# A change to a kernel

A Trainium2 kernel in raw Bass. Each change is traced through the code before it is run; then its result is given, and at the end why.

## The inputs

From the reference program:

~~~python
D_MODEL = 2048
BATCH = 1
SEQ = 256
DEPTH = 1
CHUNK = 64
D_MIX = D_MODEL
D_CONV = D_MIX // 2
D_MLSTM = D_MIX - D_CONV
CONV_K = 3
M_HEADS = 8
M_HEAD_DIM = D_MLSTM // M_HEADS
D_IN = 3 * D_CONV + 4 * D_MLSTM + 2 * M_HEADS
PEER_HEADS = 8
N_KEYS = 128
N_EXPERTS = N_KEYS * N_KEYS
PEER_TOPK = 16
PEER_QDIM = 256
PEER_HALF = PEER_QDIM // 2
PEER_BLOCK = 128
ALPHA = (2 * DEPTH) ** 0.25
BETA = (8 * DEPTH) ** -0.25
LN_EPS = 1e-5
Q_BLOCK = 128
D_MIX_2 = D_MODEL
HGRN_WIDTH = D_MIX_2 // 2
HGRN_DK = 128
HGRN_HEADS = HGRN_WIDTH // HGRN_DK
HGRN_DV = HGRN_WIDTH // HGRN_HEADS
FOX_WIDTH = D_MIX_2 - HGRN_WIDTH
FOX_HEAD_DIM = 128
FOX_HEADS = FOX_WIDTH // FOX_HEAD_DIM
D_FF = ((8 * D_MODEL // 3 + 255) // 256) * 256
CONV_WIDTH = 3
EPS = 1e-6
FOX_GATE_BIAS_OFFSET = 2.0
IN_SIZES = (HGRN_HEADS * HGRN_DK, HGRN_HEADS * HGRN_DK, HGRN_WIDTH, HGRN_WIDTH,
            FOX_WIDTH, FOX_WIDTH, FOX_WIDTH, FOX_HEADS)
D_IN_2 = sum(IN_SIZES)
def setup_inputs(seed=0):
    out = dict(first_inputs(seed))
    for name, value in second_inputs(seed + 1).items():
        if name != "x":
            out[name + "_2"] = value
    return out
def setup_inputs(seed=0):
    import zlib
    import numpy as np
    out = dict(_drawn_inputs(seed))
    spreads = {}
    factors = {'ln_in_b': 2.806,
     'conv_b': 8.0,
     'mh_norm_g': 4.107,
     'ln1_b': 3.117,
     'ln2_b': 3.267,
     'norm1_gain_2': 2.834,
     'hgrn_norm_gain_2': 7.79,
     'fox_gate_bias_2': 3.011,
     'norm2_gain_2': 11.127,
     'ffn_conv_b_2': 31.701,
     'final_norm_gain_2': 21.442}
    for name, (base, spread) in spreads.items():
        noise = np.random.default_rng([zlib.crc32(name.encode()), seed]).standard_normal(out[name].shape)
        drawn = base * np.exp(spread * noise) if base else spread * noise
        out[name] = __import__('jax').numpy.asarray(drawn.astype(out[name].dtype))
    for name, factor in factors.items():
        out[name] = (out[name] * factor).astype(out[name].dtype)
    return out
~~~

## The kernel

This version passes the check below. Parts that the changes do not touch are left out, as marked.

~~~python
from contextlib import ExitStack
import concourse.bass as bass
from concourse import mybir
F32 = mybir.dt.float32
F32R = mybir.dt.float32r
I32 = mybir.dt.int32
U32 = mybir.dt.uint32
ALU = mybir.AluOpType
ACT = mybir.ActivationFunctionType
AX = mybir.AxisListType.X
ds = bass.ds
P = 128
T = 256
TB = T // P
D = 2048
DC = D // P
W = 512
UC = 4
UNITS = DC // UC
# ... lines 20 to 22 left out
CHUNK = 64
# ... lines 24 to 41 left out
S_IN, S_OUT, S_IN2, S_OUT2, S_FF, S_DOWN = 0, 14, 18, 32, 36, 58
# ... lines 43 to 72 left out
def build(nc, inp, out, ctx):
    def sem(name):
        return ctx.enter_context(nc.semaphore(name))
    class S:
# ... lines 77 to 80 left out
        xa_ready = sem("xa_ready")
# ... lines 82 to 96 left out
        xt_ps = sem("xt_ps")
        xt_hi = sem("xt_hi")
        xt_lo = sem("xt_lo")
# ... lines 100 to 126 left out
        m_turn = sem("m_turn")
# ... lines 128 to 207 left out
    wh = [at(f"wh{k}", 32 + 8 * k, [UC, W], F32R) for k in range(2)]
    wl = [at(f"wl{k}", 48 + 8 * k, [UC, W], F32R) for k in range(2)]
    wq_early = [at(f"wq_early{k}", kb, [UC, W]) for k, kb in enumerate((32, 48, 40, 56, 80, 88))]
    XHL = at("XHL", 64, [DC, 2, T], F32R)
    XH, XL = XHL[:, :, 0, :], XHL[:, :, 1, :]
# ... lines 213 to 226 left out
    SM = 137.25
# ... lines 228 to 235 left out
    gbc = at("gbc", SM + 0.96875, [2 * DC])
# ... lines 237 to 247 left out
    XA = at("XA", PH + 9, [2, 4, T])
# ... lines 249 to 350 left out
    PS = ctx.enter_context(nc.psum_tensor("PS", [P, 8, 512], F32))
    raw_full = [sem(f"raw_full{k}") for k in range(UNITS)]
    hi_full = [sem(f"hi_full{k}") for k in range(2)]
    lo_full = [sem(f"lo_full{k}") for k in range(2)]
    w_free = [sem(f"w_free{k}") for k in range(2)]
# ... lines 356 to 387 left out
    def load_unit(sp, s, u, src):
        if not (isinstance(s, int) and s == 0):
            sp.wait_ge(lo_full[u % 2], (s - 1) * 2 + u // 2 + 1)
        sp.dma_start(raw[u][:], src).then_inc(raw_full[u], 16)
    def split_hi(act, s, u):
        act.wait_ge(raw_full[u], (s + 1) * 16)
        if not (isinstance(s, int) and s == 0 and u < 2):
            act.wait_ge(w_free[u % 2], s * 2 + u // 2)
        act.copy(wh[u % 2][:], raw[u][:]).then_inc(hi_full[u % 2], 1)
    def split_lo(dve, s, u):
        dve.wait_ge(hi_full[u % 2], s * 2 + u // 2 + 1)
        dve.tensor_tensor(wl[u % 2][:], raw[u][:], wh[u % 2][:].bitcast(F32),
                          ALU.subtract).then_inc(lo_full[u % 2], 1)
# ... lines 401 to 404 left out
    def split_hi_held(act, s, u):
        act.wait_ge(raw_full[u], (s + 1) * 16)
        if u in (0, 3):
            act.wait_ge(w_free[u % 2], s * 2)
        act.copy(held_hi(u)[:], raw[u][:]).then_inc(hi_full[u % 2], 1)
    def split_lo_held(dve, s, u):
        dve.wait_ge(hi_full[u % 2], s * 2 + u // 2 + 1)
        dve.tensor_tensor(held_lo(u)[:], raw[u][:], held_hi(u)[:].bitcast(F32),
                          ALU.subtract).then_inc(lo_full[u % 2], 1)
    def slab_ready(eng, s):
        eng.wait_ge(w_free[1], s * 2 + 2)
# ... lines 416 to 418 left out
    def near_hi(act, s):
        act.wait_ge(raw_full[2], (s + 1) * 16)
        act.copy(near[0][:], raw[2][:]).then_inc(hi_full[0], 1)
    def near_lo(dve, s):
        dve.wait_ge(hi_full[0], s * 2 + 2)
        dve.tensor_tensor(near[1][:], raw[2][:], near[0][:].bitcast(F32), ALU.subtract).then_inc(lo_full[0], 1)
# ... lines 425 to 440 left out
    def cm_out(buf):
        return PS[:, 2 * buf:2 * buf + 2, :].rearrange("p b (t n) -> p (b t) n", n=T)
# ... lines 443 to 450 left out
    def pe_wide_slab(pe, half, buf):
        pe.wait_ge(evac[buf], half)
        for u in range(UNITS):
            pe.wait_ge(lo_full[u % 2], half * 4 + buf * 2 + u // 2 + 1)
            wide_unit(pe, u, buf).then_inc(w_free[u % 2], 1)
# ... lines 456 to 467 left out
    def pe_slab(pe, half, buf, cm, events=None, slab=None, x_in=None, mix=None):
        if not (isinstance(half, int) and half == 0):
            pe.wait_ge(evac[buf], half)
        for u in range(UNITS):
            pe.wait_ge(lo_full[u % 2], half * 4 + buf * 2 + u // 2 + 1)
            if x_in:
                pe.wait_ge(x_in[0], x_in[1] + u * x_in[2])
            mm_unit(pe, u, buf, cm, mix, out_first[mix] if mix is not None and x_in and u == 0 else None).then_inc(w_free[u % 2], 1)
            for f in (events or {}).get((slab, u), ()):
                f()
    def mm_unit(pe, u, buf, cm, mix=None, parts=None):
        k = u % 2
        if cm:
            o = cm_out(buf)
            for t in range(4):
                for c in range(UC):
# ... lines 484 to 486 left out
                    pe.matmul(o[:, t, :], wh[k][:, c, x], XH[:, d, :], start=first, stop=False,
                              skip_group_check=True)
                    pe.matmul(o[:, t, :], wh[k][:, c, x], XL[:, d, :], start=False, stop=False,
                              skip_group_check=True)
                    m = pe.matmul(o[:, t, :], wl[k][:, c, x], XH[:, d, :], start=False,
                                  stop=d == DC - 1, skip_group_check=True)
# ... lines 493 to 496 left out
    def mm_tokens(pe, u, buf, tb, order=None, mix=None, parts=None):
        hi, lo = parts or ((held_hi(u), held_lo(u)) if order else (wh[u % 2], wl[u % 2]))
        xh, xl = mixed[mix] if mix is not None and u == 0 else (XH, XL)
# ... lines 500 to 502 left out
        for c in range(UC):
            d = u * UC + c
            pe.matmul(o[:, tb, :], xh[:, d, y], hi[:, c, :], start=u == order[0] and c == 0, stop=False,
                      skip_group_check=True)
            pe.matmul(o[:, tb, :], xh[:, d, y], lo[:, c, :], start=False, stop=False,
                      skip_group_check=True)
            m = pe.matmul(o[:, tb, :], xl[:, d, y], hi[:, c, :], start=False,
                          stop=u == order[-1] and c == UC - 1, skip_group_check=True)
        return m
    def near_tokens(pe, u, buf, tb, hi, lo, first, last):
        o = tm_out(buf)
        y = slice(tb * P, tb * P + P)
        for c in range(UC):
            d = u * UC + c
            pe.matmul(o[:, tb, :], XH[:, d, y], hi[:, c, :], start=first and c == 0, stop=False,
                      skip_group_check=True)
            pe.matmul(o[:, tb, :], XH[:, d, y], lo[:, c, :], start=False, stop=False, skip_group_check=True)
            m = pe.matmul(o[:, tb, :], XL[:, d, y], hi[:, c, :], start=False, stop=last and c == UC - 1,
                          skip_group_check=True)
        return m
    def whole_tokens(pe, u, buf, tb, first, last):
        for c in range(UC):
            m = pe.matmul(tm_out(buf)[:, tb, :], XV[tb][u][:, c, :], raw[u][:, c, :], start=first and c == 0,
                          stop=last and c == UC - 1, skip_group_check=True)
# ... lines 527 to 531 left out
    def x_wide(d):
        return PS[:, d // 2, (d % 2) * T:(d % 2) * T + T]
# ... lines 534 to 539 left out
    def x_hi(act, n, g0=0, g1=8):
        for g in range(g0, g1):
            act.wait_ge(S.xt_ps, 8 * n + g + 1)
            act.copy(x_part(XH, g), x_bank(n, g)).then_inc(S.xt_hi, 1)
    def x_lo(dve, n, g0=0, g1=8):
        for g in range(g0, g1):
            dve.wait_ge(S.xt_hi, 8 * n + g + 1)
            dve.tensor_tensor(x_part(XL, g), x_bank(n, g), x_part(XH, g).bitcast(F32),
                              ALU.subtract).then_inc(S.xt_lo, 1)
    SCORES = [(0, 1), (0, 1), (1, 1), (1, 1), (2, 2), (2, 2), (4, 2), (4, 2), (6, 2), (6, 2)]
    def mix_group(n, g, k):
        return mixed[n][k][:] if g == 0 else (XH, XL)[k][:, 4 * g:4 * g + 4, :]
    def mix_hi(act, n, g):
        act.copy(mix_group(n, g, 0), MIX[:, 4 * g:4 * g + 4, :]).then_inc(S.mix_hi, 1)
# ... lines 554 to 557 left out
    def out_hi(act, n, s):
        act.wait_ge(raw_full[0], (s + 1) * 16)
        act.copy(out_first[n][0][:], raw[0][:]).then_inc(hi_full[0], 1)
    def out_lo(dve, n, s):
        dve.wait_ge(hi_full[0], s * 2 + 1)
        dve.tensor_tensor(out_first[n][1][:], raw[0][:], out_first[n][0][:].bitcast(F32),
                          ALU.subtract).then_inc(lo_full[0], 1)
# ... lines 565 to 568 left out
    def _(sp):
# ... lines 570 to 576 left out
        sp.dma_start(GB[0:DC, :], inp["ln_in_g"].rearrange("(c p) -> c p", p=P)).then_inc(S.gb_in, 16)
        sp.dma_start(GB[DC:2 * DC, :], inp["ln_in_b"].rearrange("(c p) -> c p", p=P)).then_inc(S.gb_in, 16)
# ... lines 579 to 608 left out
        stream(S_OUT, w_view(inp["w_out"]), 0, 2)
# ... lines 610 to 615 left out
        stream(S_OUT + 2, w_view(inp["w_out"]), 2 * W, 2)
        wq = w_view(inp["peer_wq"])
        for u in range(UNITS):
            c = (u % 2) * 2 * UC
            sp.wait_ge(lo_full[u % 2], (S_IN2 - 1) * 2 + u // 2 + 1)
            sp.dma_start(narrow(raw[u]), wq[:, c:c + 2 * UC, (u // 2) * 2 * P:(u // 2 + 1) * 2 * P]).then_inc(raw_whole[u], 16)
        for j in range(1, 4):
            for u in range(UNITS):
                if j == 1:
                    sp.wait_ge(w_free[u // 2], S_IN2 * 2)
# ... lines 626 to 650 left out
        for u in range(UNITS):
            sp.wait_ge(lo_full[u % 2], (S_IN2 + 1) * 2 + 2)
# ... lines 653 to 688 left out
    def _(pool):
# ... lines 690 to 729 left out
        def last_row(k):
            if k < RING:
                wait_alone(pool, S.dot_done, LAST * TOPK + max(TOPK - RING + k, VCOPY) + 1, S.pool_passed)
            elif k < 2 * RING:
                wait_alone(pool, lo_full[1], 2 * S_IN2 + 1, S.pool_passed)
# ... lines 735 to 769 left out
    @block.scalar
    def _(act):
        link = Chain(act, S.act_chain, S.act_passed)
        def root(n, x):
            act.wait_ge(S.square_ready, n + 1)
            act.activation(x, x, ACT.Sqrt).then_inc(S.root_ready, 1)
        def centre_x():
            act.wait_ge(S.shift_ready, 1)
            for q in range(4):
                y = slice(q * W, q * W + W)
                act.activation(RES[:, 0, y], RES[:, 0, y], ACT.Identity, bias=nshift[:],
# ... lines 781 to 794 stand in the diff
        split_hi(act, S_IN, 0)
        act.wait_ge(S.cols_ready, 1)
        first_hi(0)
        split_hi(act, S_IN, 1)
        for u in range(1, UNITS):
            first_hi(u)
        def wg_split():
            act.wait_ge(S.small_in, 80)
            act.wait_ge(S.wg_lo, 1)
            act.copy(wg_hl[:, :, 0:16], wg_raw[:]).then_inc(S.wg_hi, 1)
        def q_out(dst, scale):
            def f(s):
                slab_ready(act, s)
                act.activation(dst[:, 4 * (s % 2):4 * (s % 2) + 4, :], cm_out(s % 2), ACT.Copy,
                               scale=scale).then_inc(evac[s % 2], 1)
            return f
        def v_out(s):
            slab_ready(act, s)
            act.copy(VX[:, :, 4 * (s % 2):4 * (s % 2) + 4, 0:DH],
                     tm_out(s % 2).rearrange("p b (h d) -> p b h d", d=DH)).then_inc(evac[s % 2], 1)
# ... lines 815 to 818 left out
        def gate_log(n, x):
            act.wait_ge(S.gate_abs, n + 1)
            link(act.activation(x, x, ACT.Exp, scale=-1.0))
            act.activation(x, x, ACT.Ln, bias=1.0).then_inc(S.gate_ln, 1)
# ... lines 823 to 825 left out
        def m_head(h):
# ... lines 827 to 829 left out
            if h >= 1:
                act.wait_ge(S.m_num, h)
                act.copy(HN[:, :, h - 1, 0:DH + 1],
                         PS[:, 7, 0:TB * (DH + 1)].rearrange("p (b d) -> p b d", b=TB)).then_inc(S.m_numcp, 1)
        def turned_out(turned, half):
            act.wait_ge(turned, half + 1)
            for tb in range(TB):
                a = act.copy(MIX[:, H + 4 * half:H + 4 * half + 4, tb * P:(tb + 1) * P],
                             PS[:, 6 + tb, :].rearrange("p (h t) -> p h t", t=P))
            a.then_inc(S.mix_y, 1)
        outs = [q_out(QT, 1.0)] * 2 + [q_out(KT, SCALE)] * 2 + [v_out] * 2 + [None] * 6 + [o_out]
        run_slabs(act, split_hi, S_IN, 14, plan(
            [(j, 3, lambda j=j: outs[j](S_IN + j)) for j in range(13) if outs[j]],
            [(1, 0, wg_split), (*slot(GATES1), lambda: gate_log(0, LA1[0:16, :])), (*slot(GATES1 + 2), m_floor)],
            [(*divmod(HEADS1 + 2 * h, UNITS), lambda h=h: m_head(h)) for h in range(H + 1)],
            [(11, 0, lambda: root(2, hr[:])), (12, 0, lambda: root(3, hr[:]))],
            [(13, 1, lambda: out_hi(act, 0, S_OUT)), (13, 2, lambda: turned_out(S.m_turn, 0))]))
        act.wait_ge(S.conv_done, 2)
        mix_hi(act, 0, 0)
        split_hi(act, S_OUT, 1)
        o_out(S_OUT - 1)
        mix_hi(act, 0, 1)
        act.wait_ge(S.mix_y, 1)
        mix_hi(act, 0, 2)
        turned_out(S.m_turn, 1)
        act.wait_ge(S.mix_y, 2)
        mix_hi(act, 0, 3)
        def keys_turned():
            for n in range(4):
                act.wait_ge(S.keyT_ps, n + 1)
                act.copy(KX[:, 4 * n:4 * n + 4, :],
# ... lines 861 to 865 left out
        run_slabs(act, split_hi, S_OUT, 3, plan([(1, 2, bound_exp), (2, 2, keys_turned)]), 1)
        for u in range(1, UNITS):
            split_hi_held(act, S_OUT + 3, u)
        root(4, rstd[:, 0:1])
        def h_out(tb):
            for q in range(4):
                g = 4 * tb + q
                act.wait_ge(S.h_ps, g + 1)
                act.copy(x_part(XF, g), h_bank(g)).then_inc(S.h_turned, 1)
        h_out(0)
        root(5, rstd[:, 1:2])
        def pq_out(j):
            act.wait_ge(q_used, UNITS * (j + 1))
            act.copy(PQ[:, 4 * j:4 * j + 4, :], cm_out(j % 2)).then_inc(q_copied, 1)
        def pq_head():
            act.wait_ge(q_used, UNITS)
            act.wait_ge(S.h_ready, 8)
            act.copy(PQ[:, 2:4, :], cm_out(0)[:, 0:2, :]).then_inc(q_copied, 1)
        def q0_out(tb):
            act.wait_ge(S.q0_ps, 2 * tb + 1)
            act.copy(Q0[:, tb, :], PS[:, 4 + 2 * tb, 0:2 * P]).then_inc(S.q0_copied, 1)
        def q0t_out(tb):
            act.wait_ge(S.q0_ps, 2 * tb + 2)
            act.copy(PQ0[:, :, tb * P:tb * P + P],
                     PS[:, 5 + 2 * tb, 0:2 * P].rearrange("p (c n) -> p c n", n=P)).then_inc(S.q0_copied, 1)
        def scores_out(n):
            h, heads = SCORES[n]
            act.wait_ge(S.score_ps, n + 1)
            act.copy(SC[:, n % TB, h:h + heads, :, :],
                     PS[:, 4 + n % 4, 0:heads * 2 * NKEY].rearrange("p (h c k) -> p h c k", h=heads, c=2)
                     ).then_inc(S.scores_cp, 1)
        def soft(n, par):
            act.wait_ge(S.soft_arg, n + 1)
            act.activation(eexp[:], tops[:], ACT.Exp, bias=nmx[:, 0:1], accum_out=esum[:]).then_inc(S.soft_exp, 1)
# ... lines 900 to 916 left out
        act.activation(adiag[:], ident[:], ACT.Copy, scale=ALPHA).then_inc(S.base_diag, 1)
# ... lines 918 to 926 left out
        def weigh(n, tb, gelu=True, rows=range(TOPK)):
# ... lines 928 to 931 left out
            for k in rows:
                if not (isinstance(n, int) and n == 0):
                    act.wait_ge(S.v_done, (n - 1) * TOPK + k + 1)
                act.activation(diag[:, k, :], ident[:], ACT.Copy, scale=ew[:, tb, k:k + 1]).then_inc(S.diag_ready, 1)
        weigh(0, 0, False)
        weigh(1, 1, False)
        lead(act, split_hi, S_IN2)
# ... lines 939 to 951 left out
        for tb in range(TB):
# ... lines 953 to 957 left out
            for i, q in enumerate(QUARTERS[tb]):
                if tb == 0:
                    act.wait_ge(S.xt_lo, 8 + i + 1)
                else:
                    act.wait_ge(S.xt_ps, 12 + i + 1)
                act.copy(XV[tb][q][:], x_bank(1, 4 * tb + q)).then_inc(S.xv, 1)
            if tb == 1:
                x_hi(act, 1, 4, 8)
        for k in range(2):
            act.wait_ge(S.xv, 8).then_inc(hi_full[k], 2)
        def wf_split():
            act.wait_ge(S.small_in, 96)
            act.wait_ge(S.wf_lo, 1)
            act.copy(wf_hl[:, :, 0:H], wf_raw[:]).then_inc(S.wf_hi, 1)
        def part(x, j):
            return x[:, 4 * j:4 * j + 4, :]
        def f_out(s):
            slab_ready(act, s)
            act.activation(part(G_F, s % 2), cm_out(s % 2), ACT.Sigmoid).then_inc(evac[s % 2], 1)
# ... lines 977 to 985 left out
        def gq_out(s):
            slab_ready(act, s)
            j = s % 2
            act.activation(part(G_Q, j), cm_out(j), ACT.Copy, scale=SCALE).then_inc(evac[j], 1)
            act.wait_ge(S.ke_arg, j + 1)
            act.activation(part(G_E, j), part(G_E, j), ACT.Exp).then_inc(S.expe_ready, 1)
        def nb_exp(j):
            act.wait_ge(S.q_decayed, j + 1)
            act.activation(part(G_K, j), part(G_B, j), ACT.Exp, scale=-1.0).then_inc(S.expnb_ready, 1)
        def fqk_out(dst, scale):
            def f(s):
                slab_ready(act, s)
                act.wait_ge(S.k_decayed, 2)
                act.activation(part(dst, s % 2), cm_out(s % 2), ACT.Copy, scale=scale).then_inc(evac[s % 2], 1)
            return f
        def tm_copy(dst):
            def f(s):
                slab_ready(act, s)
                act.wait_ge(S.nrm_used, 1)
                act.copy(dst[:, :, W * (s % 2):W * (s % 2) + W], tm_out(s % 2)).then_inc(evac[s % 2], 1)
# ... lines 1006 to 1011 left out
        def g_step(n):
            if n < H:
# ... lines 1014 to 1017 left out
                act.copy(KE[0:CHUNK, 0:NCH - 1:2, :], kt[0:CHUNK])
                act.copy(KE[CHUNK:P, 1, :], kt[CHUNK:P, 0, :]).then_inc(S.g_ke, 1)
            if n >= 2:
                act.wait_ge(S.g_o, n - 1)
                act.copy(GO[:, n - 2, :, :], PS[:, 7, 0:T].rearrange("p (b d) -> p b d", b=TB)).then_inc(S.g_ocp, 1)
        def a_step(n):
            if 2 <= n < H + 2:
# ... lines 1025 to 1028 left out
                act.copy(PM2[:, g % 2, :], PS[:, 5, 0:384]).then_inc(S.a_pTcp, 1)
            if n < H:
                e = n % 2
                act.wait_ge(S.a_max, n + 1)
                act.activation(E2[:, e, 0:P], E2[:, e, 0:P], ACT.Exp, bias=nmax[:, e, 0:1],
                               accum_out=psum_[:, e, 0:1])
                act.activation(E2[:, e, P:384], E2[:, e, P:384], ACT.Exp, bias=nmax[:, e, 1:2],
# ... lines 1036 to 1038 left out
        run_slabs(act, split_hi, S_IN2, 14, plan(
            [(j, 3, lambda j=j: outs2[j](S_IN2 + j)) for j in range(13)],
            [(0, 0, lambda: near_hi(act, S_IN2 + 1)), (0, 1, lambda: split_hi(act, S_IN2 + 1, 3))],
# ... lines 1042 to 1048 left out
            [(13, 1, lambda: out_hi(act, 1, S_OUT2)), (13, 2, lambda: turned_out(S.g_turn, 0))]), done=8)
        act.wait_ge(S.mix_a, 4)
        mix_hi(act, 1, 0)
        split_hi(act, S_OUT2, 1)
# ... lines 1053 to 1057 left out
        turned_out(S.g_turn, 1)
        act.wait_ge(S.mix_y, 4)
        mix_hi(act, 1, 3)
        run_slabs(act, split_hi, S_OUT2, 3, {}, 1)
# ... lines 1062 to 1064 left out
        split_hi(act, S_FF, 0)
        split_hi(act, S_FF, 1)
# ... lines 1067 to 1069 left out
        def gate_copy(n, s):
            slab_ready(act, s)
            act.copy(FG[:], high_out(0)).then_inc(S.ff_gate, 1)
        def up_copy(n, s):
            slab_ready(act, s)
            act.copy(FU[:], high_out(1)).then_inc(S.ff_value, 1)
# ... lines 1076 to 1078 left out
        def gate_half(n, s):
            split_hi(act, s, 2)
            split_hi(act, s, 3)
            split_hi(act, s + 1, 0)
            split_hi(act, s + 1, 1)
            gate_copy(n, s)
            split_hi(act, s + 1, 2)
            split_hi(act, s + 1, 3)
        def up_half(n, s):
            split_hi(act, s + 2, 0)
            gate_silu(n)
            split_hi(act, s + 2, 1)
# ... lines 1091 to 1095 left out
        def down_hi(j, s, u0=0, u1=UNITS):
            for u in range(u0, u1):
                split_hi(act, s, u)
                act.copy(ah[u % 2][:], FA[:, ds(j * UNITS + u, 1), :].rearrange("p o n -> p (o n)")
# ... lines 1100 to 1107 left out
        for u in range(UNITS):
            split_hi_held(act, S_DOWN + NDOWN - 1, u)
            act.copy(ah_last[u][:], FA[:, (NDOWN - 1) * UNITS + u, :]).then_inc(S.ah_full, 1)
# ... lines 1111 to 1118 left out
        for q in range(2):
            y = slice(q * W, q * W + W)
            act.activation(RES[:, 1, y], RES[:, 1, y], ACT.Copy, scale=rstd[:, 1:2]).then_inc(S.final_act, 1)
    @block.vector
    def _(dve):
        link = Chain(dve, S.dve_chain, S.dve_passed)
        def inverse_root(n, x, src, eps):
            dve.tensor_scalar(x, src, eps, None, ALU.add).then_inc(S.square_ready, 1)
# ... lines 1127 to 1130 left out
        for tb in range(TB):
# ... lines 1132 to 1134 left out
            link(a)
            link(dve.bn_aggr(mv[:, tb, :], stats[:, tb, :, :]))
            inverse_root(tb, rstd[:, tb:tb + 1], mv[:, tb, 1:2], LN_EPS)
            if tb == 0:
                dve.scalar_tensor_tensor(nshift[:], mv[:, 0, 0:1], -1.0, rstd[:, 0:1], ALU.mult,
                                         ALU.mult).then_inc(S.shift_ready, 1)
                dve.wait_ge(S.cols_ps, 1)
                dve.tensor_copy(gbc[:], PS[:, 7, 0:2 * DC]).then_inc(S.cols_ready, 1)
                dve.wait_ge(S.cols_ready, 1)
        for q in range(4):
# ... lines 1145 to 1152 stand in the diff
            dve.wait_ge(S.gain_in, 16)
            link(dve.tensor_tensor(RES[:, tb, :], RES[:, tb, :], GAIN[:], ALU.mult))
# ... lines 1155 to 1165 stand in the diff
        def h_out(s):
            slab_ready(dve, s)
            j = s % 2
            z = ZC[:, 4 * j:4 * j + 4, :]
            link(dve.tensor_tensor(z[:, :, 2:], z[:, :, 2:], cm_out(j), ALU.mult), evac[j])
            for t in range(4 * j, 4 * j + 4):
                dve.tensor_scalar(MIX[:, t, :], ZC[:, t, 2:], cols[:, 0, 16 + t:17 + t], cols[:, 0, 24 + t:25 + t],
                                  ALU.mult, ALU.add)
            for tap in (1, 0):
                link(dve.engine_nop())
                for t in range(4 * j, 4 * j + 4):
                    dve.scalar_tensor_tensor(MIX[:, t, :], ZC[:, t, tap:tap + T],
                                             cols[:, 0, 8 * tap + t:8 * tap + t + 1], MIX[:, t, :],
                                             ALU.mult, ALU.add)
            link(dve.engine_nop())
        def b_out(s):
# ... lines 1182 to 1184 left out
            link(dve.tensor_tensor(m, m, cm_out(j), ALU.mult), evac[j], S.conv_done)
# ... lines 1186 to 1201 left out
        def gate_sigmoid(n, rows, lg, la, ls, bias):
            dve.wait_ge(S.gate_ps, n + 1)
            dve.wait_ge(S.small_in, 80)
            link(dve.tensor_scalar(lg[0:rows, :], PS[0:rows, 6, 0:T], bias[0:rows, :], None, ALU.add))
            link(dve.tensor_copy(la[0:rows, :], PS[32:32 + rows, 6, 0:T]))
            link(dve.tensor_tensor(lg[0:rows, :], lg[0:rows, :], la[0:rows, :], ALU.add))
# ... lines 1208 to 1212 left out
        def m_cumulate():
            dve.wait_ge(S.gates_low, 1)
            link(dve.tensor_copy(LS1[0:H, :], PS[0:H, 7, 0:T]))
            link(dve.tensor_tensor_scan(FS[0:H, :], ones[0:H, :], LS1[0:H, :], 0.0, ALU.mult, ALU.add))
# ... lines 1217 to 1225 left out
        def m_head(h):
# ... lines 1227 to 1229 left out
            dve.tensor_scalar(E1[:, 0:T], PS[:, 5, 0:T], bcol[:, 0, h:h + 1], 0.0, ALU.add, ALU.min)
            dve.tensor_scalar(E1[:, T:384], PS[:, 5, P:T], bcol[:, 1, h:h + 1], 0.0, ALU.add,
# ... lines 1232 to 1261 left out
        def m_gate(half):
            dve.wait_ge(evac[half], 7)
            for tb in range(TB):
                hh = HN[:, tb, 4 * half:4 * half + 4, 0:DH]
                og = OG[:, tb, half * W:(half + 1) * W].rearrange("p (h d) -> p h d", d=DH)
                a = dve.tensor_tensor(hh, hh, og, ALU.mult)
            link(a, S.m_y)
        run_slabs(dve, split_lo, S_IN, 14, plan(
            [(6 + j, 3, lambda j=j: (c_out, h_out, b_out)[j // 2](6 + j)) for j in range(6)],
            [(0, 1, m_clear), (1, 0, wg_split), (1, 1, columns_out)],
            [(3, 2 * tb, lambda tb=tb: residual_gain(tb)) for tb in range(TB)],
            [(3, 2 * tb + 1, lambda tb=tb: residual_bias(tb)) for tb in range(TB)],
            [(*slot(GATES1), lambda: gate_sigmoid(0, 16, LG1, LA1, LS1, bgate)), (*slot(GATES1 + 1), m_cumulate),
             (*slot(GATES1 + 2), m_columns)],
# ... lines 1276 to 1282 stand in the diff
        mix_lo(dve, 0, 1)
        mix_lo(dve, 0, 2)
        mix_lo(dve, 0, 3)
        def res_add(scale):
            def f(s):
                slab_ready(dve, s)
                q = s - (S_OUT if s < S_OUT2 else S_OUT2)
                r = RES[:, :, q * W:(q + 1) * W]
                link(dve.scalar_tensor_tensor(r, r, scale, tm_out(s % 2), ALU.mult, ALU.add), evac[s % 2])
                dve.wait_ge(evac[s % 2], s // 2 + 1)
                for tb in range(TB):
# ... lines 1294 to 1299 left out
        def bound():
            dve.wait_ge(S.lb_exp, 2)
            link(dve.tensor_tensor(lbs[:], lb0[:], lb1[:], ALU.add))
            link(dve.reciprocal(lbs[:], lbs[:]))
            link(dve.tensor_tensor(lb[:], lb0[:], lbs[:], ALU.mult))
            link(dve.tensor_scalar(omlb[:], lb[:], -1.0, 1.0, ALU.mult, ALU.add))
        def first_norm(tb):
# ... lines 1307 to 1311 left out
            link(dve.scalar_tensor_tensor(r, r, ALPHA, tm_out(1)[:, tb, :], ALU.mult, ALU.add),
# ... lines 1313 to 1321 left out
            for q in range(4):
                y = slice(q * W, q * W + W)
                dve.wait_ge(S.h_centred, 4 * tb + q + 1)
                dve.scalar_tensor_tensor(RES[:, tb, y], RES[:, tb, y], rstd[:, tb:tb + 1], BIAS[:, y], ALU.mult,
                                         ALU.add).then_inc(S.h_ready, 1)
        run_slabs(dve, split_lo, S_OUT, 3, plan(each(res_add(ALPHA), S_OUT, 2), [(1, 1, bound_arg), (2, 1, bound)]), 1)
        for u in range(1, UNITS):
            split_lo_held(dve, S_OUT + 3, u)
        res_add(ALPHA)(S_OUT + 2)
# ... lines 1331 to 1352 left out
        def pair_sums():
            link(dve.tensor_copy(bidf[:], bidx[:]))
            link(dve.tensor_tensor(cand[:], bcast(best[:, 0, :].unsqueeze(2), [TOPK, TOPK]),
                                   bcast(best[:, 1, :].unsqueeze(1), [TOPK, TOPK]), ALU.add))
# ... lines 1357 to 1380 left out
        def experts_out(tb):
            link(dve.tensor_reduce(eids[:], hot[:], AX, ALU.add))
            link(dve.scalar_tensor_tensor(eidf[:], eids[:, 0, :], float(NKEY), eids[:, 1, :], ALU.mult, ALU.add))
# ... lines 1384 to 1388 left out
        def dot_rows(n, tb, k0=0, k1=TOPK):
            for k in range(k0, k1):
# ... lines 1391 to 1395 left out
                dve.tensor_tensor_reduce(ub[k % RING][:], ub[k % RING][:], RES[:, tb, :], 1.0, 0.0, ALU.mult,
                                         ALU.add, dots[:, tb, k:k + 1]).then_inc(S.dot_done, 1)
# ... lines 1398 to 1449 left out
        split_lo(dve, S_IN2, 0)
# ... lines 1451 to 1453 left out
        split_lo(dve, S_IN2, 1)
        dot_rows(LAST, 1, TOPK // 2)
        weights(LAST, 1)
        def last_row(k):
# ... lines 1458 to 1460 left out
            else:
                a = dve.scalar_tensor_tensor(RES[:, 1, :], last_buf(k), ew[:, 1, k:k + 1], RES[:, 1, :],
                                             ALU.mult, ALU.add)
# ... lines 1464 to 1467 left out
        def second_norms(tb):
# ... lines 1469 to 1477 left out
            for q, y in enumerate(parts):
                dve.wait_ge(S.z_centred, 4 * tb + q + 1)
                dve.scalar_tensor_tensor(RES[:, tb, y], RES[:, tb, y], r1, BIAS[:, y], ALU.mult,
                                         ALU.add).then_inc(S.z_ready, 1)
            dve.wait_ge(S.z_squared, 4 * tb + 4)
            link(dve.tensor_reduce(m1, msq4[:, tb, :], AX, ALU.add))
            dve.tensor_scalar(r1, m1, 1.0 / D, RMS_EPS, ALU.mult, ALU.add).then_inc(S.square_ready, 1)
# ... lines 1485 to 1502 left out
        for q in range(4):
            r = RES[:, 1, q * W:(q + 1) * W]
            dve.wait_ge(S.acc_done, q + 1)
            dve.tensor_tensor(r, r, PS[:, 4 + q, :], ALU.add).then_inc(S.ffsum, 1)
        dve.wait_ge(S.ffsum, 4)
        dve.wait_ge(*last_sem(15))
        for q in range(4):
            y = slice(q * W, (q + 1) * W)
            dve.scalar_tensor_tensor(RES[:, 1, y], last_buf(15)[:, y], ew[:, 1, 15:16], RES[:, 1, y],
                                     ALU.mult, ALU.add).then_inc(S.last_sum, 1)
# ... lines 1513 to 1519 left out
        dve.wait_ge(S.xt_lo, 16)
# ... lines 1521 to 1531 left out
        def f_fix(j):
            dve.wait_ge(evac[j], S_IN2 // 2 + 2)
            for h in range(4 * j, 4 * j + 4):
                a = dve.tensor_scalar(G_F[:, h, :], G_F[:, h, :], omlb[:, h:h + 1], lb[:, h:h + 1], ALU.mult, ALU.add)
            link(a, S.f_ready)
        def f_cumulate(j):
            dve.wait_ge(S.lnf_ready, j + 1)
            for h in range(4 * j, 4 * j + 4):
                a = dve.tensor_tensor_scan(G_B[:, h, :], smask[:], G_E[:, h, :], 0.0, ALU.mult, ALU.add)
            link(a, S.b_ready)
        def q_fix(j):
# ... lines 1543 to 1545 left out
            last = bc[:, :, CHUNK - 1:CHUNK]
            dve.wait_ge(S.b_ready, j + 1)
            link(dve.tensor_tensor(ec, bcast(last, [4 * NCH, CHUNK]), bc, ALU.subtract), S.ke_arg)
            link(dve.tensor_scalar(G_F[:, hs, :], G_F[:, hs, :], -1.0, 1.0, ALU.mult, ALU.add))
# ... lines 1550 to 1558 left out
        def a_cumulate():
            dve.wait_ge(S.gate_ln, 2)
            link(dve.tensor_tensor_scan(BP2[0:H, :], ones[0:H, :], LS2[0:H, :], 0.0, ALU.mult, ALU.add))
# ... lines 1562 to 1565 left out
        def g_step(n):
            if n >= 1:
# ... lines 1568 to 1573 left out
                for c in (1, 2):
                    link(dve.scalar_tensor_tensor(ST[:, c, :], ST[:, c - 1, :], dcay[:, h, c:c + 1],
                                                  PS[:, 6, c * P:c * P + P], ALU.mult, ALU.add))
# ... lines 1577 to 1582 left out
        def g_stats(tb):
# ... lines 1584 to 1591 left out
            link(dve.tensor_tensor(hr[:], hr[:], hmv[:, :, 1], ALU.add))
# ... lines 1593 to 1605 left out
        def a_step(n):
            if n < H:
# ... lines 1608 to 1611 left out
                for a, tb in ((0, 0), (P, 1), (2 * P, 1)):
                    b = dve.scalar_tensor_tensor(E2[:, e, a:a + P], PS[:, 4, a:a + P], bcol[:, tb, h:h + 1],
                                                 maskneg[:, a:a + P], ALU.add, ALU.add)
# ... lines 1615 to 1626 left out
        run_slabs(dve, split_lo, S_IN2, 14, plan(
            [(0, 0, lambda: near_lo(dve, S_IN2 + 1)), (0, 1, lambda: split_lo(dve, S_IN2 + 1, 3))],
# ... lines 1629 to 1638 left out
            [(13, 1, lambda: g_gate(0)), (13, 1, lambda: out_lo(dve, 1, S_OUT2))]), done=8)
        mix_lo(dve, 1, 0)
        split_lo(dve, S_OUT2, 1)
# ... lines 1642 to 1645 left out
        run_slabs(dve, split_lo, S_OUT2, 3, plan(each(res_add(1.0), S_OUT2, 2)), 1)
# ... lines 1647 to 1649 left out
        def third_norm(tb):
# ... lines 1651 to 1653 left out
            link(dve.tensor_tensor(r, r, tm_out(1)[:, tb, :], ALU.add), *([evac[1]] if tb else []))
# ... lines 1655 to 1657 left out
            link(dve.tensor_tensor(m1, m1, mv[:, tb, 1:2], ALU.add))
# ... lines 1659 to 1665 left out
        split_lo(dve, S_FF, 0)
        split_lo(dve, S_FF, 1)
# ... lines 1668 to 1673 left out
        def gate_centre(n):
            dve.wait_ge(S.ff_gate, n + 1)
            link(dve.tensor_tensor(FG[:], FG[:], low_out(0), ALU.add), evac[0])
            for t in range(4):
                a = dve.tensor_scalar(FY[:, t, :], FG[:, t, :], col((2, 0), n, t), col((2, FC), n, t),
                                      ALU.mult, ALU.add)
            link(a)
        def gate_tap(n, back, place):
            for t in range(4):
                a = dve.scalar_tensor_tensor(FY[:, t, back:], FG[:, t, 0:T - back], col(place, n, t),
                                             FY[:, t, back:], ALU.mult, ALU.add)
            link(a)
        def up_out(n, s):
            dve.wait_ge(S.ff_value, n + 1)
            link(dve.tensor_tensor(FU[:], FU[:], low_out(1), ALU.add), evac[1])
# ... lines 1689 to 1691 left out
        def ff_pair(n, s, first=False):
            if not first:
                split_lo(dve, s, 0)
                split_lo(dve, s, 1)
                up_out(n - 1, s - 1)
            split_lo(dve, s, 2)
            split_lo(dve, s, 3)
            split_lo(dve, s + 1, 0)
            split_lo(dve, s + 1, 1)
            gate_centre(n)
            split_lo(dve, s + 1, 2)
            gate_tap(n, 1, (1, FC))
            split_lo(dve, s + 1, 3)
# ... lines 1705 to 1711 left out
        def down_lo(j, s, u0=0, u1=UNITS):
            for u in range(u0, u1):
                split_lo(dve, s, u)
# ... lines 1715 to 1729 left out
        def last_adds(tb):
            for b in range(4):
                r = RES[:, tb, b * W:(b + 1) * W]
                dve.wait_ge(S.down_done, 4 * tb + b + 1)
                dve.tensor_tensor(r, r, PS[:, 4 * tb + b, :], ALU.add).then_inc(S.summed, 1)
        def last_root(tb):
            r1, m1 = rstd[:, tb:tb + 1], msq[:, tb:tb + 1]
            dve.wait_ge(S.squares, 4 * tb + 4)
            link(dve.tensor_reduce(m1, msq4[:, tb, :], AX, ALU.add))
            dve.tensor_scalar(r1, m1, 1.0 / D, RMS_EPS, ALU.mult, ALU.add).then_inc(S.square_ready, 1)
# ... lines 1740 to 1759 left out
    def _(pe):
        pe.wait_ge(S.consts, 1)
        pe.wait_ge(S.gb_in, 32)
        pe.transpose(PS[:, 7, 0:2 * DC], GB[0:2 * DC, :], ident[0:2 * DC, 0:2 * DC]).then_inc(S.cols_ps, 1)
        pe.wait_ge(S.cols_ready, 1)
        for tb in range(TB):
            for q in range(4):
                pe.wait_ge(S.xhat, 4 * tb + q + 1)
                for d in range(4 * q, 4 * q + 4):
                    m = pe.transpose(x_wide(d)[:, tb * P:tb * P + P], RES[:, tb, d * P:d * P + P], ident[:])
                m.then_inc(S.xt_ps, 1)
        def turn_columns():
            pe.wait_ge(S.stage_in, 7 * 16)
            pe.wait_ge(S.xt_lo, 8)
# ... lines 1774 to 1776 left out
        def gate_logits(width, parts, ready):
            pe.wait_ge(ready, 2)
            for d in range(DC):
                pe.matmul(PS[0:32 + width, 6, 0:T], parts[:, d, :], XH[:, d, :], start=d == 0, stop=False,
                          skip_group_check=True)
                m = pe.matmul(PS[0:32, 6, 0:T], parts[:, d, 0:32], XL[:, d, :], start=False, stop=d == DC - 1,
                              skip_group_check=True)
# ... lines 1784 to 1824 left out
        def m_turn(half):
            pe.wait_ge(S.m_numcp, H)
            turn_heads(half, lambda tb, h: HN[:, tb, h, 0:DH], S.m_y, S.m_turn, 0)
        def g_turn(half):
            pe.wait_ge(S.mix_a, H)
            turn_heads(half, lambda tb, h: GO[:, h, tb, :], S.g_y, S.g_turn, 2)
        def turn_keys():
            pe.wait_ge(S.keys_in, 16 * 2 * H)
            pe.wait_ge(S.mix_y, 2)
            for n in range(4):
                for k in range(4):
                    m = pe.transpose(PS[:, 4 + n, k * P:k * P + P], KR[:, 4 * n + k, :], ident[:])
                m.then_inc(S.keyT_ps, 1)
        m_events = plan(
            [(1, 1, turn_columns)],
            [(*slot(GATES1), lambda: gate_logits(16, wg_hl, S.wg_lo)), (*slot(GATES1 + 1), forgets_down),
# ... lines 1841 to 1848 stand in the diff
        def turn_first(tb):
            for q in range(4):
                pe.wait_ge(S.h_ready, 4 * tb + q + 1)
                for c in range(4):
                    m = pe.transpose(h_bank(4 * tb + q)[:, c, :], RES[:, tb, (4 * q + c) * P:(4 * q + c + 1) * P],
                                     ident[:])
                m.then_inc(S.h_ps, 1)
        s = S_OUT + 3
        pe.wait_ge(evac[1], s // 2)
        for u in range(UNITS):
            pe.wait_ge(lo_full[u % 2], s * 2 + u // 2 + 1)
            m = mm_tokens(pe, u, 1, 0, (0, 1, 2, 3), 0)
        m.then_inc(S.out_half, 1)
        for u in (0, 3, 1, 2):
# ... lines 1863 to 1866 left out
            if u in (0, 3):
                m.then_inc(w_free[u % 2], 2)
        m.then_inc(S.out_half, 1)
        def q0_unit(tb, u):
            y = slice(tb * P, tb * P + P)
            for c in range(2 * UC):
                d = u * 2 * UC + c
                m = pe.matmul(PS[:, 4 + 2 * tb, 0:2 * P], XF[:, d, y], narrow(raw[u])[:, c, :], start=d == 0,
                              stop=d == DC - 1)
# ... lines 1876 to 1881 left out
        def q1_tile(u, t):
            for c in range(2 * UC):
                d = (u % 2) * 2 * UC + c
                m = pe.matmul(cm_out(0)[:, t, :], narrow(raw[u])[:, c, t * P:t * P + P], XF[:, d, :],
                              start=d == 0 and t == 0, stop=d == DC - 1, skip_group_check=True)
            return m
        def query_slab(j):
            if j >= 2:
                pe.wait_ge(q_copied, j - 1)
            for u in range(UNITS):
                pe.wait_ge(raw_whole[u], 16 * (j + 1))
                for t in range(4):
                    for c in range(UC):
                        d = u * UC + c
                        m = pe.matmul(cm_out(j % 2)[:, t, :], wq_buf(j, u)[:, c, t * P:t * P + P], XF[:, d, :],
                                      start=d == 0 and t % 2 == 0, stop=d == DC - 1, skip_group_check=True)
# ... lines 1898 to 1936 left out
        def base_rows(tb):
            for b in range(4):
                pe.matmul(PS[:, 4 * tb + b, :], adiag[:], RES[:, tb, b * W:(b + 1) * W], start=True, stop=False,
                          skip_group_check=True)
        def v_rows(n, tb):
            for k in range(TOPK):
                pe.wait_ge(v_full[k % RING], (n * (TOPK // RING) + k // RING + 1) * 16)
                pe.wait_ge(S.diag_ready, n * TOPK + k + 1)
                for b in range(4):
                    m = pe.matmul(PS[:, 4 * tb + b, :], diag[:, k, :], vb[k % RING][:, b * W:(b + 1) * W],
                                  start=False, stop=False, skip_group_check=True)
# ... lines 1948 to 1961 left out
        def turn_quarters(tb):
            for i, q in enumerate(QUARTERS[tb]):
# ... lines 1964 to 1967 left out
                m.then_inc(S.xt_ps, 1)
        for j, k in enumerate(PE_ROWS):
# ... lines 1970 to 1973 left out
            for b in range(4):
                m = pe.matmul(PS[:, 4 + b, :], diag[:, k, :], last_buf(k)[:, b * W:(b + 1) * W],
                              start=False, stop=False, skip_group_check=True)
# ... lines 1977 to 1980 left out
        pe.wait_ge(S.xt_lo, 12)
        pe.wait_ge(S.xv, 4)
        for u in range(2):
            pe.wait_ge(lo_full[u], 2 * S_IN2 + 1)
            near_tokens(pe, u, 0, 0, wh[u], wl[u], u == 0, False)
# ... lines 1986 to 1993 left out
        for u in range(2, UNITS):
            pe.wait_ge(S.xv, 3 + u)
            whole_tokens(pe, u, 0, 1, u == 2, False).then_inc(lo_full[u % 2], 1)
        for u in range(2):
            pe.wait_ge(S.xv, 7 + u)
            whole_tokens(pe, u, 1, 1, u == 0, False).then_inc(lo_full[u], 1)
        for u in range(2):
            pe.wait_ge(S.xt_lo, 13 + u)
            near_tokens(pe, u, 0, 1, wh[u], wl[u], False, u == 1).then_inc(w_free[u], 3)
        for u in range(2, UNITS):
            pe.wait_ge(lo_full[u % 2], (S_IN2 + 1) * 2 + 2)
            pe.wait_ge(S.xt_lo, 13 + u)
            hi, lo = near if u == 2 else (wh[1], wl[1])
            for tb in range(TB):
                m = near_tokens(pe, u, 1, tb, hi, lo, False, u == UNITS - 1)
            m.then_inc(w_free[u % 2], 1)
        def g_step(n):
# ... lines 2011 to 2023 left out
            if n >= 2:
# ... lines 2025 to 2029 left out
                for tb in range(TB):
                    o = PS[:, 7, tb * P:tb * P + P]
                    pe.matmul(o, AT[:, g % 2, tb, :], G_V[:, tb, g * DH:(g + 1) * DH], start=True, stop=True,
                              skip_group_check=True)
                    for c in range(2 * tb, 2 * tb + 2):
# ... lines 2035 to 2037 left out
                        m = pe.matmul(o[r, :], G_Q[:, g, c * CHUNK:(c + 1) * CHUNK], ST[:, c - 1, :],
                                      start=False, stop=True, skip_group_check=True)
# ... lines 2040 to 2053 left out
        def a_step(n):
# ... lines 2055 to 2073 left out
            if n >= 3:
# ... lines 2075 to 2082 left out
                pe.matmul(PS[:, 6, P:T], FV[:, 1, v], PM2[:, e, T:384], start=False, stop=True,
                          skip_group_check=True).then_inc(S.a_out, 1)
# ... lines 2085 to 2090 left out
        for s in range(S_IN2 + 2, S_OUT2):
            n = s - S_IN2
            pe_slab(pe, s // 2, s % 2, n not in (10, 11, 12, 13), in2_events, n)
        for s in range(S_OUT2, S_OUT2 + 3):
            pe_slab(pe, s // 2, s % 2, False, plan([(0, 0, lambda: g_turn(1))]), s - S_OUT2,
                    (S.mix_lo, 5, 1) if s == S_OUT2 else None, 1)
        def turn_third(tb):
            for q in range(4):
                pe.wait_ge(S.nrm_part, 8 + 4 * tb + q + 1)
                if tb == 1:
                    pe.wait_ge(S.xt_lo, 16 + q + 1)
                for c in range(4):
                    m = pe.transpose(bank4(4 + q)[:, c, :], NRM[:, tb, (4 * q + c) * P:(4 * q + c + 1) * P], ident[:])
                m.then_inc(S.xt_ps, 1)
        def wide_tokens(u, tb):
            y = slice(tb * P, tb * P + P)
            for t in range(4):
# ... lines 2108 to 2110 left out
                for c in range(UC):
                    x = slice(t * P, t * P + P)
                    d = u * UC + c
                    pe.matmul(o[:, :, y], wh[u][:, c, x], XHL[:, d, :, y], start=d == 0 and tb == 0, stop=False,
                              skip_group_check=True)
                    m = pe.matmul(low_out(0)[:, t, y], wl[u][:, c, x], XH[:, d, y], start=False, stop=False,
                                  skip_group_check=True)
# ... lines 2118 to 2120 left out
        for u in range(UNITS):
            pe.wait_ge(lo_full[u % 2], s * 2 + u // 2 + 1)
# ... lines 2123 to 2125 left out
        for u in (0, 3, 1, 2):
# ... lines 2127 to 2129 left out
            if u in (0, 3):
                m.then_inc(w_free[u % 2], 2)
        m.then_inc(S.out_half, 1)
        pe.wait_ge(evac[0], S_FF // 2)
        for u in range(2):
            pe.wait_ge(lo_full[u], S_FF * 2 + 1)
            pe.wait_ge(S.xt_lo, 16 + u + 1)
            wide_tokens(u, 0)
        turn_third(1)
        for u in range(2):
            pe.wait_ge(S.xt_lo, 20 + u + 1)
            wide_tokens(u, 1).then_inc(w_free[u], 1)
        for u in range(2, UNITS):
            pe.wait_ge(lo_full[u % 2], S_FF * 2 + 2)
            pe.wait_ge(S.xt_lo, 20 + u + 1)
            wide_unit(pe, u, 0).then_inc(w_free[u % 2], 1)
# ... lines 2146 to 2149 left out
        def down(j, s, first=False):
            for u in range(UNITS):
                k = u % 2
                pe.wait_ge(lo_full[k], s * 2 + u // 2 + 1)
                pe.wait_ge(S.al_full, j * UNITS + u + 1)
                for tb in range(TB):
# ... lines 2156 to 2158 left out
                    for b in range(4):
                        o = PS[:, 4 * tb + b, :]
                        for n, (x, w) in enumerate(((ah, wh), (ah, wl), (al, wh))):
                            m = pe.matmul(o, x[k][:, y], w[k][:, b, :], start=first and u == 0 and n == 0,
                                          stop=False, skip_group_check=True)
                m.then_inc(w_free[k], 1)
# ... lines 2165 to 2168 left out
        for tb in range(TB):
            y = slice(tb * P, tb * P + P)
            for u in range(UNITS):
                if tb == 0:
                    pe.wait_ge(lo_full[u % 2], s * 2 + u // 2 + 1)
                    pe.wait_ge(S.al_full, (NDOWN - 1) * UNITS + u + 1)
                for b in range(4):
                    o = PS[:, 4 * tb + b, :]
                    for n, (x, w) in enumerate(((ah_last, held_hi), (ah_last, held_lo), (al_last, held_hi))):
                        m = pe.matmul(o, x[u][:, y], w(u)[:, b, :], start=False, stop=u == UNITS - 1 and n == 2,
                                      skip_group_check=True)
# ... lines 2180 to 2199 left out
~~~

## The check

Each version is built for the chip and then run in the instruction-level simulator with its race detector on. The run must end, and the outputs must be finite and agree with the reference within bounds. A version can fail by a data race, a semaphore race, a deadlock, NaN or inf, wrong values, a read of memory that it has not written, or a refusal by the build. The simulator fills memory that was never written with NaN and refuses most reads of bytes that still belong to an earlier tile.

## Change 1, to the kernel above

~~~diff
--- before.py
+++ after.py
@@ -781,14 +781,11 @@
                                scale=rstd[:, 0:1]).then_inc(S.xhat, 1)
         def first_hi(u):
             act.wait_ge(S.xt_ps, 5 + u)
-            if u >= 2:
-                act.wait_ge(S.xt_lo, 2 * u - 2)
             for c in range(UC):
                 d = u * UC + c
-                act.activation(XA[:, u % 2, c, :], x_wide(d), ACT.Identity, bias=gbc[:, DC + d:DC + d + 1],
-                               scale=gbc[:, d:d + 1]).then_inc(S.xa_ready, 1)
-            act.wait_ge(S.xa_ready, UC * u + UC)
-            act.copy(XH[:, u * UC:u * UC + UC, :], XA[:, u % 2, :, :]).then_inc(S.xt_hi, 2)
+                m = act.activation(XH[:, d, :], x_wide(d), ACT.Identity, bias=gbc[:, DC + d:DC + d + 1],
+                                   scale=gbc[:, d:d + 1])
+            m.then_inc(S.xt_hi, 2)
         root(0, rstd[:, 0:1])
         centre_x()
         root(1, rstd[:, 1:2])
@@ -1145,8 +1142,15 @@
             y = slice(q * W, q * W + W)
             dve.tensor_scalar(RES[:, 1, y], RES[:, 1, y], mv[:, 1, 0:1], rstd[:, 1:2], ALU.subtract,
                               ALU.mult).then_inc(S.xhat, 1)
+        def first_whole(u):
+            dve.wait_ge(S.xt_ps, 5 + u)
+            for c in range(UC):
+                d = u * UC + c
+                dve.tensor_scalar(XA[:, u % 2, c, :], x_wide(d), gbc[:, d:d + 1], gbc[:, DC + d:DC + d + 1],
+                                  ALU.mult, ALU.add).then_inc(S.xa_ready, 1)
         def first_lo(u):
             dve.wait_ge(S.xt_hi, 2 * u + 2)
+            dve.wait_ge(S.xa_ready, UC * u + UC)
             dve.tensor_tensor(XL[:, u * UC:u * UC + UC, :], XA[:, u % 2, :, :], XH[:, u * UC:u * UC + UC, :].bitcast(F32),
                               ALU.subtract).then_inc(S.xt_lo, 2)
         def residual_gain(tb):
@@ -1155,11 +1159,13 @@
         def residual_bias(tb):
             dve.wait_ge(S.norm_in, 16)
             link(dve.tensor_tensor(RES[:, tb, :], RES[:, tb, :], BIAS[:], ALU.add))
-        split_lo(dve, S_IN, 0)
-        first_lo(0)
-        split_lo(dve, S_IN, 1)
-        for u in range(1, UNITS):
+        for u in range(UNITS):
+            first_whole(u)
+            if u < 2:
+                split_lo(dve, S_IN, u)
             first_lo(u)
+            if u == 2:
+                split_lo(dve, S_IN, u)
         def c_out(s):
             slab_ready(dve, s)
             link(dve.tensor_copy(ZC[:, 4 * (s % 2):4 * (s % 2) + 4, 2:], cm_out(s % 2)), evac[s % 2])
@@ -1276,7 +1282,7 @@
             [(*divmod(HEADS1 + 2 * h, UNITS), lambda h=h: m_head(h)) for h in range(H)],
             [(10, 1, lambda: m_scale(0)), (10, 2, lambda: m_stats(0)), (11, 0, lambda: m_norm(0)),
              (11, 1, lambda: m_scale(1)), (11, 2, lambda: m_stats(1)), (12, 0, lambda: m_norm(1)),
-             (13, 1, lambda: m_gate(0)), (13, 1, lambda: out_lo(dve, 0, S_OUT))]))
+             (13, 1, lambda: m_gate(0)), (13, 1, lambda: out_lo(dve, 0, S_OUT))]), done=3)
         mix_lo(dve, 0, 0)
         split_lo(dve, S_OUT, 1)
         m_gate(1)
@@ -1841,8 +1847,25 @@
              (*slot(GATES1 + 2), lambda: gates_return(0, BP1))],
             [(*divmod(HEADS1 + 2 * h, UNITS), lambda h=h: m_head(h)) for h in range(H + 1)],
             [(13, 2, lambda: m_turn(0))])
-        for s in range(S_IN, S_OUT):
-            pe_slab(pe, s // 2, s % 2, s not in (4, 5, 12, 13), m_events, s, (S.xt_lo, 2, 2) if s == 0 else None)
+        def first_products(u, w, x, last=False):
+            for t in range(4):
+                for c in range(UC):
+                    d = u * UC + c
+                    m = pe.matmul(cm_out(0)[:, t, :], w[u % 2][:, c, t * P:t * P + P], x[:, d, :],
+                                  start=w is wh and x is XH and d == 0 and t % 2 == 0, stop=last and d == DC - 1,
+                                  skip_group_check=True)
+            return m
+        for u in range(UNITS):
+            pe.wait_ge(hi_full[u % 2], u // 2 + 1)
+            pe.wait_ge(S.xt_hi, 2 * u + 2)
+            pe.wait_ge(S.xa_ready, UC * u + UC)
+            first_products(u, wh, XH)
+            pe.wait_ge(lo_full[u % 2], u // 2 + 1)
+            first_products(u, wl, XH)
+            pe.wait_ge(S.xt_lo, 2 * u + 2)
+            first_products(u, wh, XL, True).then_inc(w_free[u % 2], 1)
+        for s in range(S_IN + 1, S_OUT):
+            pe_slab(pe, s // 2, s % 2, s not in (4, 5, 12, 13), m_events, s)
         out_events = plan([(0, 0, lambda: m_turn(1)), (2, 2, turn_keys)])
         for s in range(S_OUT, S_OUT + 3):
             pe_slab(pe, s // 2, s % 2, False, out_events, s - S_OUT, (S.mix_lo, 1, 1) if s == S_OUT else None, 0)
~~~

### Trace

1. Hunks in order.
 - ACT `first_hi(u)`: drops the wait on `xt_lo`, the write of `XA` and the wait on `xa_ready`. It now writes `XH[:, d, :]` straight from `x_wide(d)` (PSUM) with `gbc`; the last of four activations adds 2 to `xt_hi`.
 - DVE `first_whole(u)`: new. It reads `x_wide(d)` and `gbc`, writes `XA[:, u % 2, c, :]`, and adds 1 to `xa_ready` per op. `first_lo` gains a wait on `xa_ready`.
 - DVE prologue: a new loop over u, with `split_lo` of units 0, 1 and 2.
 - DVE `run_slabs` for `S_IN`: `done=3`.
 - PE: slab 0 leaves `pe_slab` for `first_products` in three passes per unit, on `cm_out(0)`, with waits on `hi_full`, `xt_hi`, `xa_ready`, `lo_full` and `xt_lo`. The remaining loop starts at `S_IN + 1`.

2. ACT, PSUM source. `x_wide(d)` is `PS[:, d // 2, ...]`, so unit u covers d = 4u..4u+3, banks 2u and 2u+1: u=0 banks 0 and 1, u=1 banks 2 and 3, u=3 banks 6 and 7. The wait is `S.xt_ps, 5 + u`. Transposes count tb=0 as 1..4 and tb=1 as 5..8, so 5+u means both token halves of that unit's banks are written. PE's transposes are then at most on higher banks. Data and PE write order are sound.

3. ACT, destination. Are the first three activations covered by an increment on the fourth? The trn2 ScalarE queue is strict FIFO by the Trainium skill's TensorE page, and the increment fires when the fourth completes. `XH` has no earlier writer in the printed lines, so the dropped `xt_lo` wait guarded only the reuse of `XA` halves, which ACT no longer writes. `gbc` is covered by `act.wait_ge(S.cols_ready, 1)` before `first_hi(0)`. Writing F32R from an activation is legal on the same terms as the old F32R copy.

4. DVE, `XA`. u=0 writes half 0, with `xa_ready` reaching 4; `first_lo(0)` waits for 4 and `xt_hi` 2. u=1 uses half 1, with 8 and 4. u=2 rewrites half 0, last read by `first_lo(0)`. Is that read finished? Before u=2 the DVE has waited for `xa_ready` 8, increments of ops issued after `first_lo(0)` on the in-order engine, so yes. u=3 rewrites half 1 after the wait for 12 in `first_lo(2)`, which likewise follows `first_lo(1)`. The reuse is ordered. `gbc` is covered on DVE by its own `cols_ready` wait.

5. DVE operand legality. `dve.tensor_scalar(XA..., x_wide(d), gbc[...], gbc[...], ALU.mult, ALU.add)` has one PSUM tensor input and two `[P, 1]` scalars of one dtype; the output is SBUF. Legal. Numerically, ACT uses one fused rounding and DVE perhaps two; `XL = XA - XH` absorbs the rounding of `XH`, so the sum is still `XA`.

6. The same PSUM banks from two engines. ACT at u=0: `act.wait_ge(S.xt_ps, 5 + u)`, then four reads of banks 0 and 1. DVE at u=0: `dve.wait_ge(S.xt_ps, 5 + u)`, then four reads of banks 0 and 1. Does anything order the two? ACT's remaining waits before the reads are `raw_full[0]`, `cols_ready` and `xt_ps`; none comes from `first_whole(0)`. DVE's first wait on `xt_hi` is in `first_lo(0)`, after all its reads. Both streams therefore start on the same increment, over all 128 partitions and in the same d order. The Trainium skill's PSUM page says that two engines on one bank and quadrant collide, names ScalarE reading against VectorE reading, and says the hardware raises an error and returns mostly wrong data instead of stalling.

7. Does a later unit escape? At u=1 ACT runs on after `split_hi(act, S_IN, 1)`; DVE comes after `first_lo(0)`. ACT may have passed by then, but no semaphore makes it so. At u=3 DVE is behind `split_lo` of unit 2, which waits `hi_full[0]` ≥ 2; ACT issues that split after `first_hi(3)`, so u=3 is ordered. Units 0, 1 and 2 are not.

8. The old text had DVE read `XA` from SBUF instead of the bank. Elsewhere, for tb=0, ACT waits `S.xt_lo, 8 + i + 1` before `act.copy(XV[tb][q][:], x_bank(1, 4 * tb + q))`, that is, until DVE's read has been counted. `x_lo` also reads its bank only after `xt_hi`. These printed readers take turns; the new pair does not.

9. PE on slab 0. u=0 writes banks 0 and 1 after `xt_hi` 2 and `xa_ready` 4, so both readers have left them. Start is set only for `wh`, `XH`, d=0 and t even: t=0 clears bank 0, t=2 clears bank 1. t=1 and t=3 find clear bits and overwrite. Later passes accumulate, and `stop` falls at d=15 of the third pass. `w is wh` and `x is XH` compare the same objects. The factor order matches the three products of `mm_unit`.

10. Semaphore counts. `hi_full[u % 2]` and `lo_full[u % 2]` ≥ `u // 2 + 1` give 1, 1, 2, 2; `xt_lo` 2..8; `xa_ready` 4..16. `w_free` gets 1 per unit, as in `pe_slab`. Slab 1 begins in banks 2 and 3 after `xa_ready` 16, so their readers are finished.

11. Deadlock. DVE's `split_lo` of unit 2 needs `hi_full[0]` 2; ACT's `split_hi` of unit 2 needs `w_free[0]` 1; PE's third pass at u=0 needs `xt_lo` 2, from `first_lo(0)`, already issued. PE at u=3 needs `first_lo(3)`, which follows, and `split_lo` of unit 3 from `run_slabs`. No cycle shows. The body of `run_slabs` is left out. Its use with `done=8` and events at (0, 0) suggests that skipped units still run their events, so `done=3` should match the three units split.

12. Events of slab 0 on PE are no longer run. The printed ones begin at (1, 1); the `GATES1` and `HEADS1` values are left out, but `wg_split` at (1, 0) must precede the gates, so none seems lost.

13. Weighing: counts, flags and order among PE, DVE and ACT hold, and no cycle or uninitialised read appears. The fault met first is the unordered ACT and DVE reading of banks 0 and 1 at unit 0, released by one increment. The forecast is a PSUM bank conflict; the remaining doubt is whether the check counts two reads as a conflict.

Verdict before the run: it fails with a data race (chance of passing: 36 in 100).

### Result

The version failed with a data race.

~~~text
PsumBankConflict: PSUM bank conflict (core 0): Activation READ(PS) and the earlier DVE READ(PS) both use PSUM bank 0, partitions 0-31, and nothing orders them: the earlier instruction is DVE instruction #22 and engine Activation is only synchronized with DVE instructions through #17.
Prior Instruction I-3409 : DVE TensorScalarPtr out=[dt.float32@XA_97_set+256:[[2048, 128], [1, 256]]] in=[dt.float32@PS_set+256:[[4096, 128], [1, 256]], dt.float32@gbc_86_set+1:[[32, 128], [1, 1]], dt.float32@gbc_86_set+17:[[32, 128], [1, 1]]] op0=AluOpType.mult reverse0=False op1=AluOpType.add reverse1=False apply_transpose=False is_tensor_scalar_addr=False is_scalar_tensor_tensor=False is_tensor_tensor_scan=False negate_second_output=False  update:S[xa_ready]++1
Current Instruction I-2062 : ACT Activation wait:S[xt_ps]>=5 out=[dt.float32r@XHL_63_set:[[8192, 128], [1, 256]]] in=[dt.float32@PS_set:[[4096, 128], [1, 256]], dt.float32@gbc_86_set+16:[[32, 128], [1, 1]], dt.float32@gbc_86_set:[[32, 128], [1, 1]], 0] func=ActivationFunctionType.Identity 
~~~

## Trying a fix

Step 6 found this: Activation I-2062 and DVE I-3409 (#22) both read PSUM bank 0, partitions 0-31, with Activation synchronized only through #17. The repair makes `first_whole` wait for `xt_hi`; making ACT wait for `xa_ready` 16 would deadlock against `split_lo` of unit 2.

~~~diff
--- before.py
+++ after.py
@@ -1145,4 +1145,5 @@
         def first_whole(u):
             dve.wait_ge(S.xt_ps, 5 + u)
+            dve.wait_ge(S.xt_hi, 2 * u + 2)
             for c in range(UC):
                 d = u * UC + c
~~~

`xt_hi` reaches 2 * u + 2 only when ACT's fourth read of unit u completes, so DVE enters both banks afterwards, for all four units. ACT's `first_hi` waits only for `xt_ps`, so the new wait closes no cycle, and PE still waits for both readers. The remaining risk is a fault hidden by the first one: the left-out body of `run_slabs` with `done=3`, or an overlap of `XA` with an unprinted buffer. Chance of passing: 85 in 100.

The patched version passed the check.

The run confirms that the new wait in `first_whole` orders the pair and that no hidden fault shows in the simulator; the patched version was not run on a chip. It cures the fault in units 0 to 2; unit 3 was already ordered. It gives up the overlap of the two engines' reads within a unit: DVE waits for both of the unit's banks, although only a shared bank conflicts. The printed code shows no other place to mend.

## Why change 1 failed

The rule comes from the message and the Trainium skill's PSUM page: two engines on one bank and quadrant must be ordered, reads included. In the passing kernel ACT alone read `x_wide(d)`; DVE read the SBUF copy `XA` after `xt_hi`.

A chip would be harmed where the reads overlap: that page measures ScalarE-read with VectorE-read raising `PSUM_COLLISION`, with mostly wrong data. This version on a chip: not run.

The trace in hindsight. The forecast was right, and step 6 decided it. The recount in step 7 holds: unit 3 was ordered, because DVE's `split_lo` of unit 2 waits for `hi_full[0]` at 2, which ACT reaches after `first_hi(3)`; units 0 to 2 were open.

The result settles the doubt in step 13: the checker does count two reads as a conflict. Step 11 on `done=3` and step 12 on the slab 0 events rested on left-out lines. The patched version keeps DVE's `done=3` and leaves the PE code as it was, so neither was a fault under this check.

To carry over. When a change makes a second engine access a PSUM bank, for instance to recompute what it used to read from an SBUF copy, check that a semaphore orders the two engines wherever they share a bank and a 32-partition quadrant. Two engines' reads of one bank and quadrant need that order too, and waiting for the same producer count does not give it.
